# A change to a kernel

A Trainium2 kernel in raw Bass. Each change is traced through the code before it is run; then its result is given, and at the end why.

## The inputs

From the reference program:

~~~python
D_MODEL = 1024
BATCH = 1
SEQ = 256
DEPTH = 2
CHUNK = 64
Q_BLOCK = 128
P_DIM = 256
MLA_HEADS = 8
MLA_NOPE = 64
MLA_ROPE = 32
MLA_V = 64
Q_LORA = 256
KV_LORA = 256
ROPE_BASE = 10000.0
SB_HEADS = 8
SB_DIM = 64
FOX_HEADS = 16
FOX_DIM = 64
D_FF = ((-(-8 * D_MODEL // 3)) + 255) // 256 * 256
DEEPNORM_ALPHA = (2.0 * DEPTH) ** 0.25
DEEPNORM_BETA = (8.0 * DEPTH) ** -0.25
N_EVEN = (DEPTH + 1) // 2
N_ODD = DEPTH // 2
IN_A = Q_LORA + KV_LORA + MLA_ROPE
IN_B = 3 * SB_HEADS * SB_DIM
IN_C = 3 * FOX_HEADS * FOX_DIM + FOX_HEADS
MIX_A = MLA_HEADS * MLA_V + SB_HEADS * SB_DIM
MIX_C = FOX_HEADS * FOX_DIM
DEPTH_2 = 1
D_MIX = D_MODEL
RET_HEADS = 4
RET_DK = 128
RET_DV = 128
RET_CHUNK = 128
NSA_HEADS = 8
NSA_KV_GROUPS = 2
NSA_HPG = NSA_HEADS // NSA_KV_GROUPS
NSA_DH = 64
CMP_LEN = 32
CMP_STRIDE = 16
CMP_HID = 256
SEL_BLOCK = 64
SEL_TOPN = 16
WINDOW = 512
FORCED_SCORE = 1e9
ROPE_THETA = 10000.0
PEER_HEADS = 8
PEER_NKEYS = 128
PEER_TOPK = 16
PEER_DQ = 256
def setup_inputs(seed=0):
    out = dict(first_inputs(seed))
    for name, value in second_inputs(seed + 1).items():
        if name != "x":
            out[name + "_2"] = value
    return out
def setup_inputs(seed=0):
    import zlib
    import numpy as np
    out = dict(_drawn_inputs(seed))
    spreads = {}
    factors = {'a_q_norm': 8.0,
     'a_kv_norm': 8.0,
     'ple_b_gate': 8.0,
     'b_ada_2': 3.448,
     'g_norm_mix_2': 8.0,
     'pe_cmp_k_2': 8.0,
     'pe_cmp_v_2': 8.0,
     'w_cmp_k1_2': 3.569,
     'b_cmp_k1_2': 8.0,
     'w_cmp_k2_2': 3.546,
     'b_cmp_v1_2': 40.966,
     'g_norm_ffn_2': 7.647,
     'g_norm_final_2': 7.789}
    for name, (base, spread) in spreads.items():
        noise = np.random.default_rng([zlib.crc32(name.encode()), seed]).standard_normal(out[name].shape)
        drawn = base * np.exp(spread * noise) if base else spread * noise
        out[name] = __import__('jax').numpy.asarray(drawn.astype(out[name].dtype))
    for name, factor in factors.items():
        out[name] = (out[name] * factor).astype(out[name].dtype)
    return out
~~~

## The kernel

This version passes the check below. Parts that the changes do not touch are left out, as marked.

~~~python
from contextlib import ExitStack
import numpy as np
import concourse.bass as bass
from concourse import mybir
F32 = mybir.dt.float32
F32R = mybir.dt.float32r
U32 = mybir.dt.uint32
ALU = mybir.AluOpType
ACT = mybir.ActivationFunctionType
AX = mybir.AxisListType
ENG = mybir.EngineType
P = 128
S = 256
NT = S // P
D = 1024
KD = D // P
HALF = 512
F = 2816
KF = F // P
ALPHA = 4.0 ** 0.25
NH = 8
DH = 64
FOXH = 16
CHUNK = 64
NOPE, ROPE = 64, 32
QKD = NOPE + ROPE
RH, RDK = 4, 128
NCB = (S - 32) // 16 + 1
# ... lines 29 to 32 left out
LEAD = 32
# ... lines 34 to 37 left out
BIG = 1.0e30
TINY = float(np.finfo(np.float32).tiny)
KEEP = {}
# ... lines 41 to 57 left out
class Lane:
    def __init__(self, nc, engine, name):
        self.e, self.sem, self.n, self.seen = engine, nc.alloc_semaphore(f"{name}_done"), 0, {}
    def did(self, instruction):
        instruction.then_inc(self.sem, 1)
        self.n += 1
        return (self.sem, self.n)
    def wait(self, *results):
        for r in results:
            if r is None:
                continue
            sem, value = r
            if self.seen.get(id(sem), 0) < value:
                self.e.wait_ge(sem, value)
                self.seen[id(sem)] = value
def build(nc, a, out):
# ... lines 74 to 76 left out
    T, C, V, G = pe.e, act.e, dve.e, pool.e
    lanes = (pe, act, dve, pool)
    base = ExitStack()
    def barrier(who=lanes):
        for lane in who:
            lane.wait(*[(o.sem, o.n) for o in lanes if o.n], used_to_now())
    def release():
        barrier((act, dve, pool))
    def sb(stack, name, shape, dt=F32):
        return stack.enter_context(nc.sbuf_tensor(name, shape, dt))
    def load(engine, dst, src, name):
        sem = nc.alloc_semaphore(f"ld_{name}")
        engine.dma_start(dst, src).then_inc(sem, 16)
        return (sem, 16)
    bank = [base.enter_context(nc.psum_tensor(f"bank{i}", [P, HALF], F32))[:, :] for i in range(8)]
# ... lines 92 to 94 left out
    xh = sb(base, "xh", [P, KD, S], F32R)
    xl = sb(base, "xl", [P, KD, S], F32R)
# ... lines 97 to 99 left out
    mod = sb(base, "mod", [P, 6 * KD])
    gains = sb(base, "gains", [P, 2 * KD])
    nhalf = sb(base, "nhalf", [P, 4])
    ident = keep[:, slice(*KEEP["ident"])]
    iota = keep[:, slice(*KEEP["iota"])]
    ones = keep[:, slice(*KEEP["ones"])]
    def vcol(name, k=0, n=1):
        return vec[:, VEC[name][0] + k:VEC[name][0] + k + n]
# ... lines 108 to 113 left out
    def load_piece(slot, q):
        src = stream[bass.ds(q, 1)].rearrange("a p n -> (a p) n")
        sp.dma_start(ring[slot][:, :], src).then_inc(landed[slot], 16)
# ... lines 117 to 128 left out
    def split(q, i=None, low=V):
# ... lines 130 to 134 left out
        C.activation(wh[q % AHEAD][:, :], ring[slot][:, :], ACT.Copy).then_inc(s_high, 1)
        low.wait_ge(s_high, s + (q + 1))
        low.tensor_tensor(wl[q % AHEAD][:, :], ring[slot][:, :], wh[q % AHEAD][:, :],
                          ALU.subtract).then_inc(s_low, 1)
    def piece_ops(q, s, products):
        T.wait_ge(s_low, s + (q + 1))
        products(wh[q % AHEAD], wl[q % AHEAD]).then_inc(s_used, 1)
    def step(products, low=V):
        q = pos["q"]
        piece_ops(q, 0, products)
        if q + AHEAD < pieces:
            split(q + AHEAD, low=low)
        pos["q"] = q + 1
        ada_step()
        return (s_used, q + 1)
    def mm3(o, left, right, start, stop):
        T.matmul(o, left[0], right[0], start=start, stop=False, skip_group_check=True)
        T.matmul(o, left[0], right[1], start=False, stop=False, skip_group_check=True)
        return T.matmul(o, left[1], right[0], start=False, stop=stop, skip_group_check=True)
    operand = {"ready": []}
    def need_x(k):
        if operand["ready"]:
            pe.wait(operand["ready"][k // 2])
    def project(left, nk, dst, width=HALF, need=None):
        per = PIECE // width
        for k0 in range(0, nk, per):
            def products(h, l, k0=k0):
                for kk in range(min(per, nk - k0)):
                    k = k0 + kk
                    if left[0] is xh:
                        need_x(k)
                    if need:
                        need(k)
                    for t in range(NT):
                        ts = slice(t * P, (t + 1) * P)
                        last = mm3(dst[t], (left[0][:, k, ts], left[1][:, k, ts]),
                                   (h[:, kk * width:(kk + 1) * width], l[:, kk * width:(kk + 1) * width]),
                                   k == 0, k == nk - 1)
                return last
            done = step(products)
        return done
    def feature_piece(dst, low=V):
        def products(h, l):
            for k in range(KD):
                need_x(k)
                last = mm3(dst, (h[:, k * P:(k + 1) * P], l[:, k * P:(k + 1) * P]),
                           (xh[:, k, :], xl[:, k, :]), k == 0, k == KD - 1)
            return last
        return step(products, low)
    ada = {"next": None, "turn": 0, "every": 2}
    def ada_step():
# ... lines 186 to 189 left out
        if n < 6 * KD:
            act.wait(ada["done"][n - 2] if n >= 2 else None)
            C.dma_start(ada["tile"][n % 2][:, :], a["w_ada"][n]).then_inc(ada["sem"][n % 2], 16)
        if n >= 1:
            m = n - 1
            t = ada["tile"][m % 2]
            dve.wait((ada["sem"][m % 2], 16 * (m // 2 + 1)), ada["cond"])
            ada["done"].append(dve.did(V.tensor_tensor_reduce(
                out=t[:, :], in0=t[:, :], in1=ada["silu_c"][:, :], scale=1.0, scalar=0.0,
                op0=ALU.mult, op1=ALU.add, accum_out=mod[:, m:m + 1])))
        ada["next"] = n + 1
    def turn(src, dst_banks, ready):
        out = []
        for j in range(KD // 2):
            pe.wait(*ready[j])
# ... lines 205 to 211 left out
    def split_banks(banks, turned, gain=None, bias=None, tmp=None):
        operand["ready"] = []
        highs = []
        for j in range(len(banks) + 1):
            if j < len(banks):
                if gain is None:
                    act.wait(turned[j])
                    src = banks[j][:, :].rearrange("p (a t) -> p a t", a=2)
                else:
                    k = 2 * j
                    dve.wait(turned[j])
                    g = dve.did(V.tensor_scalar(tmp[:, k, :], banks[j][:, 0:S], gain(k), bias(k), ALU.mult, ALU.add))
                    act.wait(g)
                    g = act.did(C.activation(tmp[:, k + 1, :], banks[j][:, S:2 * S], ACT.Identity, bias=bias(k + 1),
                                             scale=gain(k + 1)))
                    act.wait(g)
                    src = tmp[:, k:k + 2, :]
                highs.append((act.did(C.activation(xh[:, 2 * j:2 * j + 2, :], src, ACT.Copy)), src))
            if j > 0:
                i = j - 1
                hi, src = highs[i]
                dve.wait(hi)
                operand["ready"].append(dve.did(V.tensor_tensor(xl[:, 2 * i:2 * i + 2, :], src, xh[:, 2 * i:2 * i + 2, :],
                                                                ALU.subtract)))
# ... lines 236 to 240 left out
    def name(s):
        uid[0] += 1
        return f"{s}_{uid[0]}"
    def residual_and_stats(z, st, g, y, scale, banks):
        dve.wait(y)
        gs = slice(g * HALF, (g + 1) * HALF)
        for t in range(NT):
            m = dve.did(V.scalar_tensor_tensor(z[:, t, gs], x[:, t, gs], scale, banks[t][:, :], ALU.mult, ALU.add))
        dve.wait(m)
        for t in range(NT):
            s = dve.did(V.bn_stats(st[:, t, g, :], z[:, t, gs]))
        return s
    def layer_norm_into_x(z, st, stats_done, g, b, rows, scope):
# ... lines 254 to 265 left out
        normed = []
# ... lines 267 to 271 left out
        turned = turn(z, bank[4:8], [normed] * 4)
        for t in range(NT):
            pool.wait(normed[t])
            m = pool.did(G.tensor_tensor(x[:, t, :], z[:, t, :], rows[0], ALU.mult))
            pool.wait(m)
            xd = pool.did(G.tensor_tensor(x[:, t, :], x[:, t, :], rows[1], ALU.add))
        lo = split_banks(bank[4:8], turned, lambda k: vcol(g, k), lambda k: vcol(b, k), tmp)
        return lo, xd
    def rope(dst, src, cos, sin, h, d, scope_tiles, ready, free=None):
# ... lines 281 to 287 left out
        dve.wait(*ready, free)
# ... lines 289 to 293 left out
    def values(o_banks, col, dv, w, v):
        T.matmul(o_banks[0][:, col:col + dv], w[:, 0:P], v[0], start=True, stop=True, skip_group_check=True)
        T.matmul(o_banks[1][:, col:col + dv], w[:, P:2 * P], v[0], start=True, stop=False, skip_group_check=True)
        return T.matmul(o_banks[1][:, col:col + dv], w[:, 2 * P:3 * P], v[1], start=False, stop=True,
                        skip_group_check=True)
    def head_region(b, h):
        return b[(h % 2) * DH:(h % 2 + 1) * DH, (h // 2 % 2) * S:(h // 2 % 2 + 1) * S]
    def values_T(o, w, v, first=True, last=True):
        T.matmul(o, v[0], w[:, 0:S], start=first, stop=False, skip_group_check=True)
        return T.matmul(o[:, P:S], v[1], w[:, S:384], start=False, stop=last, skip_group_check=True)
    def new_operand():
        operand["ready"] = [None] * (KD // 2)
    def deliver(j, b, done):
        src = b[:, :].rearrange("p (a t) -> p a t", a=2)
        act.wait(done)
        hi = act.did(C.activation(xh[:, 2 * j:2 * j + 2, :], src, ACT.Copy))
        dve.wait(hi)
        operand["ready"][j] = dve.did(V.tensor_tensor(xl[:, 2 * j:2 * j + 2, :], src, xh[:, 2 * j:2 * j + 2, :],
                                                      ALU.subtract))
    def softmax_heads(units, mask, scale, base, ready, opened_by=None):
        n = name("sm")
        scope = ExitStack()
        sc = [sb(scope, f"{n}_s{i}", [P, 384]) for i in range(3)]
        pr = [sb(scope, f"{n}_p{i}", [P, 384]) for i in range(4)]
        pt = [sb(scope, f"{n}_t{i}", [P, 384]) for i in range(2)]
        nm = sb(scope, f"{n}_m", [P, len(units), NT])
        sums = sb(scope, f"{n}_sum", [P, len(units), NT])
        rec = sb(scope, f"{n}_rec", [P, len(units), NT])
        masked, expd, normed, turned, moved, valued = {}, {}, {}, {}, {}, {}
        pe.wait(*ready)
        for st in range(len(units) + 4):
# ... lines 325 to 328 left out
            if u < len(units):
                _, q, k, v, extra, gate, _, _ = units[u]
                b = bank[u % 3]
                pe.wait(masked.get(u - 3))
                ex = extra is not None
# ... lines 334 to 339 left out
                scored = pe.did(last)
                dve.wait(scored, expd.get(u - 3))
                masked[u] = dve.did(V.scalar_tensor_tensor(sc[u % 3][:, :], b[:, 0:384], scale, mask,
                                                           ALU.mult, ALU.add))
                dve.wait(masked[u])
                V.tensor_reduce(nm[:, u, 0:1], sc[u % 3][:, 0:P], AX.X, ALU.max, negate=True)
                mx = dve.did(V.tensor_reduce(nm[:, u, 1:2], sc[u % 3][:, P:384], AX.X, ALU.max, negate=True))
                act.wait(mx, turned.get(u - 4))
                C.activation(pr[u % 4][:, 0:P], sc[u % 3][:, 0:P], ACT.Exp, bias=nm[:, u, 0:1],
                             accum_out=sums[:, u, 0:1])
                expd[u] = act.did(C.activation(pr[u % 4][:, P:384], sc[u % 3][:, P:384], ACT.Exp,
                                               bias=nm[:, u, 1:2], accum_out=sums[:, u, 1:2]))
            u = st - 1
            if 0 <= u < len(units):
                gate = units[u][5]
                dve.wait(expd[u])
# ... lines 356 to 361 left out
                pool.wait(m, expd[u])
                dve.wait(m)
                normed[u] = [
                    dve.did(V.tensor_scalar(pr[u % 4][:, 0:P], pr[u % 4][:, 0:P], rec[:, u, 0:1], None, ALU.mult)),
                    pool.did(G.tensor_scalar(pr[u % 4][:, P:384], pr[u % 4][:, P:384], rec[:, u, 1:2], None, ALU.mult))]
            u = st - 3
            if 0 <= u < len(units):
                b = bank[3 + u % 2]
                pe.wait(*normed[u], moved.get(u - 2))
                for c in range(3):
                    last = T.transpose(b[:, c * P:(c + 1) * P], pr[u % 4][:, c * P:(c + 1) * P], ident)
                turned[u] = pe.did(last)
                lane = dve if u % 2 else act
                lane.wait(turned[u], valued.get(u - 2))
                if u % 2:
                    moved[u] = dve.did(V.tensor_copy(pt[u % 2][:, :], b[:, 0:384]))
                else:
                    moved[u] = act.did(C.activation(pt[u % 2][:, :], b[:, 0:384], ACT.Copy))
            u = st - 4
            if 0 <= u < len(units):
                h, _, _, v, _, _, first, last_of_head = units[u]
                b = bank[5 + h // 4 % 2]
                pe.wait(moved[u])
                if h % 4 == 0 and first and h >= 8:
                    pe.wait(operand["ready"][base // 2 + h // 4 - 2])
                valued[u] = pe.did(values_T(head_region(b, h), pt[u % 2], v, first and not opened_by, last_of_head))
                if h % 4 == 3 and last_of_head:
# ... lines 389 to 394 stand in the diff
            b = banks[j % len(banks)]
            pe.wait(*ready, done.get(j - len(banks)))
            for kk in range(2):
                for t in range(NT):
                    s = src[2 * j + kk](t)
                    last = T.transpose(b[0:s.shape[1], kk * S + t * P:kk * S + (t + 1) * P], s, ident)
            tr = pe.did(last)
            rows = s.shape[1]
            act.wait(tr)
            done[j] = act.did(C.activation(dst[0:rows, 2 * j:2 * j + 2, :],
                                           b[0:rows, :].rearrange("p (a t) -> p a t", a=2), ACT.Copy,
                                           scale=scale))
        return done[len(src) // 2 - 1]
    early = ExitStack()
    con = sb(early, "con", [P, EARLY["_size"]])
    def cst(nm_, lo=0, n=None):
        b0, e0 = EARLY[nm_]
        return con[:, b0 + lo:(e0 if n is None else b0 + lo + n)]
    layers = ExitStack()
    rows = sb(layers, "rows", [P, 5, D])
    ada["tile"] = [sb(layers, f"ada{i}", [P, D]) for i in range(2)]
    ada["sem"] = [nc.alloc_semaphore(f"ada_landed{i}") for i in range(2)]
    ada["silu_c"] = sb(layers, "silu_c", [P, D])
    ada["done"] = []
# ... lines 419 to 421 left out
    for j in range(KD // 2):
        js = slice(2 * j, 2 * j + 2)
        act.wait(ld_xt[j])
        hi = act.did(C.activation(xh[:, js, :], xt_f[:, js, :], ACT.Copy))
        dve.wait(hi)
        operand["ready"].append(dve.did(V.tensor_tensor(xl[:, js, :], xt_f[:, js, :], xh[:, js, :], ALU.subtract)))
# ... lines 428 to 431 left out
    def load_behind(used, dst, src, nm_):
        G.wait_ge(s_used, used)
        return load(G, dst, src, nm_)
    ld_con = load_behind(1, con[:, :], a["early"], "early")
    ld_x = load_behind(3, x[:, :, :], a["x_tm"], "x_tm")
    later = {}
    def mixer_a():
        scope = ExitStack()
        sbv = sb(scope, "sb_v", [P, NT, HALF])
        va = sb(scope, "va", [P, NT, HALF])
        qT = sb(scope, "qa_T", [P, NH, S])
        kT = sb(scope, "ka_T", [P, NH, S])
        sqT = sb(scope, "sbq_T", [P, NH // 2, S])
        skT = sb(scope, "sbk_T", [P, NH // 2, S])
        heads_scope, scope = scope, ExitStack()
# ... lines 447 to 450 left out
        ss = sb(scope, "c_ss", [P, 2 * NT])
# ... lines 452 to 461 left out
        for lane in lanes:
            lane.wait(ld_keep, ld_con, ld_vec, half_set)
# ... lines 464 to 474 left out
        normed = []
# ... lines 476 to 482 left out
        for dst, b in ((sbq, bank[4:6]), (sbk, bank[6:8]), (sbv, bank[4:6])):
# ... lines 484 to 489 left out
            if dst is sbq:
                q_out = c
                turned = []
                for j in range(2):
                    pe.wait(*normed)
# ... lines 495 to 500 left out
                for k in range(4):
                    dve.wait(turned[k // 2])
# ... lines 503 to 507 left out
                lo = dve.did(V.tensor_tensor(cl[:, :, :], cT[:, :, :], ch[:, :, :], ALU.subtract))
# ... lines 509 to 514 left out
        for t in range(NT):
            rd, _ = rope(kr_t[:, t:t + 1, :], bank[3][:, t * ROPE:(t + 1) * ROPE].rearrange("p (h d) -> p h d", h=1),
# ... lines 517 to 527 left out
        for t in range(NT):
            rd, _ = rope(qa[:, t, :, NOPE:QKD], bank[4 + t][:, 0:256].rearrange("p (h d) -> p h d", h=NH),
# ... lines 530 to 540 left out
        barrier()
        q1 = pair_turn(qT, [lambda t, h=h: qa[:, t, h, :] for h in range(NH)], [], bank[0:2])
        k1 = pair_turn(kT, [lambda t, h=h: ka[:, t, h, :] for h in range(NH)], [], bank[2:4])
        q2 = pair_turn(sqT, [lambda t, m=m: sbq[:, t, m * P:(m + 1) * P] for m in range(4)], [], bank[4:6], DH ** -0.5)
        k2 = pair_turn(skT, [lambda t, m=m: sbk[:, t, m * P:(m + 1) * P] for m in range(4)], [], bank[6:8])
        barrier()
        scope.close()
        scope = ExitStack()
# ... lines 549 to 558 left out
        spz, cum, left, valued, ex, ln = {}, {}, {}, {}, {}, {}
        pe.wait((act.sem, act.n), (dve.sem, dve.n), (pool.sem, pool.n))
        for h in range(NH):
            b = bank[h]
            rs = slice((h % 2) * DH, (h % 2) * DH + DH)
            T.matmul(b[:, 0:S], skT[rs, h // 2, 0:P], sqT[rs, h // 2, :], start=True, stop=False,
                     skip_group_check=True)
# ... lines 566 to 568 left out
            ab = act.did(C.activation(az[:, h, :], b[:, 0:384], ACT.Abs))
            act.wait(ab)
            ex[h] = act.did(C.activation(lz[:, h, :], az[:, h, :], ACT.Exp, scale=-1.0))
        for h0 in range(0, NH, 2):
            act.wait(ex[h0 + 1])
            ln[h0] = ln[h0 + 1] = act.did(C.activation(lz[:, h0:h0 + 2, :], lz[:, h0:h0 + 2, :], ACT.Ln, bias=1.0))
        for st in range(NH + 1):
            h = st
            if h < NH:
                dve.wait(ln[h])
                s1 = dve.did(V.scalar_tensor_tensor(az[:, h, :], bank[h][:, 0:384], 0.0, lz[:, h, :], ALU.max, ALU.add))
                dve.wait(s1)
                spz[h] = dve.did(V.tensor_tensor(lz[:, h, :], az[:, h, :], cst("past_neg"), ALU.mult))
                b = bank[h]
                pe.wait(spz[h])
                T.matmul(b[:, 0:384], cst("suffix"), lz[:, h, :], start=False, stop=False, skip_group_check=True)
                cum[h] = pe.did(T.matmul(b[:, P:S], ones, lz[:, h, S:384], start=False, stop=True,
                                      skip_group_check=True))
            h = st - 1
            if h >= 0:
                dve.wait(cum[h])
                left[h] = dve.did(V.scalar_tensor_tensor(az[:, h, :], bank[h][:, 0:384], 0.0, cst("past_add"),
                                                         ALU.min, ALU.add))
                act.wait(left[h], valued.get(h - 2))
                used = act.did(C.activation(wz[h % 2][:, :], az[:, h, :], ACT.Exp))
                pe.wait(used)
                valued[h] = pe.did(values_T(head_region(bank[h // 4 * 4], h), wz[h % 2],
                                            [sbv[:, s, h * DH:(h + 1) * DH] for s in range(2)]))
                if h % 4 == 3:
                    deliver(2 + h // 4, bank[h // 4 * 4], valued[h])
# ... lines 599 to 655 stand in the diff
        sg = [sb(scope, f"silu{layer}_{i}", [P, S]) for i in range(3)]
        hf = [sb(scope, f"h_full{layer}_{i}", [P, S]) for i in range(3)]
        s_silu = nc.alloc_semaphore(f"silu_done{layer}")
        s_gate = nc.alloc_semaphore(f"gate_steps{layer}")
        q0 = pos["q"]
        def tile(u, i):
            n3 = 0 if i is None else i * 3
            s = 0 if i is None else i * BODY
            q = q0 + 2 * u
            ga, gb = bank[u % 3], bank[3 + u % 3]
            for piece, g in ((0, ga), (1, gb)):
                if piece == 0:
                    if i is not None or u >= 3:
                        T.wait_ge(s_gate, 3 * n3 + 3 * (u - 3) + 1 if i is not None else 3 * (u - 3) + 1)
                def products(h, l, g=g):
                    for k in range(KD):
                        if i is None:
                            need_x(k)
                        last = mm3(g[:, 0:S], (h[:, k * P:(k + 1) * P], l[:, k * P:(k + 1) * P]),
                                   (xh[:, k, :], xl[:, k, :]), k == 0, k == KD - 1)
                    return last
                piece_ops(q + piece, s, products)
# ... lines 678 to 696 left out
            V.tensor_tensor(lrow, hf[u % 3][:, :], hrow, ALU.subtract).then_inc(s_gate, 1)
# ... lines 698 to 705 left out
        sums = [bank[6], bank[7], bank[1], bank[4]]
        for g in range(2):
            y = project((hh, hl), KF, sums[2 * g:2 * g + 2],
                        need=lambda k: pe.wait((s_gate, 3 * max(k + 1, KF - 2))))
            done = residual_and_stats(z, st, g, y, ALPHA, sums[2 * g:2 * g + 2])
# ... lines 711 to 717 left out
    def ple(scope, layer, last_layer, loaded, x_done):
# ... lines 719 to 721 left out
        h = act.did(C.activation(phh[:, :, :], pf[:, :, :], ACT.Copy))
        dve.wait(h)
        p_ready = dve.did(V.tensor_tensor(pll[:, :, :], pf[:, :, :], phh[:, :, :], ALU.subtract))
        sig = {}
        for g in range(2):
            y = project((xh, xl), KD, bank[2 * g:2 * g + 2])
            gs = slice(g * HALF, (g + 1) * HALF)
            for t in range(NT):
                dve.wait(y)
                b = dve.did(V.tensor_tensor(u[:, t, gs], bank[2 * g + t][:, :], rows[:, 4, gs], ALU.add))
                act.wait(b)
                sig[t, g] = act.did(C.activation(u[:, t, gs], u[:, t, gs], ACT.Sigmoid))
        pe.wait(p_ready)
        done = []
        for g in range(2):
            y = project((phh, pll), 2, bank[4 + 2 * g:6 + 2 * g])
            gs = slice(g * HALF, (g + 1) * HALF)
            for t in range(NT):
                dve.wait(y, sig[t, g], x_done)
                m = dve.did(V.tensor_tensor(u[:, t, gs], u[:, t, gs], bank[4 + 2 * g + t][:, :], ALU.mult))
                lane = dve if g else pool
                lane.wait(m, x_done)
                done.append(lane.did(lane.e.tensor_tensor(x[:, t, gs], x[:, t, gs], u[:, t, gs], ALU.add)))
        if not last_layer:
            turned = turn(x, bank[0:4], [done[0:2], done[0:2], done[2:4], done[2:4]])
# ... lines 747 to 767 stand in the diff
        scope.close()
        ada["every"] = 2
        scope = ExitStack()
        z = sb(scope, f"z{layer}", [P, NT, D])
        st = sb(scope, f"stats{layer}", [P, NT, 2, 6])
        ple_operand = ple_load(scope, layer)
        sd = ffn(z, st, scope, layer, xd)
        lo, xd = layer_norm_into_x(z, st, sd, f"ln2_g{layer}", f"ln2_b{layer}", (rows[:, 2, :], rows[:, 3, :]), scope)
        if layer == 1:
            ada["every"] = 1
            while ada["next"] <= 6 * KD:
                ada_step()
            mb = dve.did(V.tensor_tensor(mod[:, :], mod[:, :], vcol("b_ada", 0, 6 * KD), ALU.add))
            dve.wait(mb)
            V.scalar_tensor_tensor(gains[:, 0:KD], mod[:, KD:2 * KD], 1.0, vcol("g_mix", 0, KD), ALU.add, ALU.mult)
            gd = dve.did(V.scalar_tensor_tensor(gains[:, KD:2 * KD], mod[:, 4 * KD:5 * KD], 1.0, vcol("g_ffn", 0, KD),
                                                ALU.add, ALU.mult))
            dve.wait(gd)
        ada["every"] = 0
        done = ple(scope, layer, layer == 1, ple_operand, xd)
        release()
        scope.close()
    barrier()
    layers.close()
    def rms_operand(scope, which, x_done, banks):
        n = name("rms")
        sq = sb(scope, f"{n}_sq", [P, NT, D])
        ss = sb(scope, f"{n}_ss", [P, NT])
        sv = sb(scope, f"{n}_sv", [P, NT])
        rr = sb(scope, f"{n}_rr", [P, NT])
        tmp = sb(scope, f"{n}_tmp", [P, KD, S])
        act.wait(*x_done)
        s = act.did(C.activation(sq[:, 0, :], x[:, 0, :], ACT.Square, accum_out=ss[:, 0:1]))
        dve.wait(*x_done)
        s2 = dve.did(V.tensor_tensor_reduce(out=sq[:, 1, :], in0=x[:, 1, :], in1=x[:, 1, :], scale=1.0, scalar=0.0,
                                            op0=ALU.mult, op1=ALU.add, accum_out=ss[:, 1:2]))
        dve.wait(s, s2)
        e = dve.did(V.tensor_scalar(sv[:, :], ss[:, :], 1.0 / D, 1e-6, ALU.mult, ALU.add))
# ... lines 806 to 808 left out
        normed = [act.did(C.activation(sq[:, 0, :], x[:, 0, :], ACT.Copy, scale=rr[:, 0:1])),
                  dve.did(V.tensor_scalar(sq[:, 1, :], x[:, 1, :], rr[:, 1:2], None, ALU.mult))]
        turned = turn(sq, banks, [normed] * 4)
# ... lines 812 to 826 left out
    scope = ExitStack()
# ... lines 828 to 830 left out
    scope = ExitStack()
# ... lines 832 to 834 left out
    inner = ExitStack()
# ... lines 836 to 852 left out
    for n, (dst, kind) in enumerate(((rq, "r"), (rk, "r"), (rv, None), (rg, "silu"), (nq, "n"))):
        b = bank[2 * (n % 3):2 * (n % 3) + 2]
        pe.wait(freed.get(n - 3))
# ... lines 856 to 901 left out
    kT = {n: sb(inner, f"kT_{n}", [P, 2, S]) for n in kdup}
# ... lines 903 to 907 left out
        last = T.transpose(bank[7][:, t * 32:t * 32 + 3 * NH], gt_f[:, t * P:(t + 1) * P], ident[0:3 * NH, 0:3 * NH])
# ... lines 909 to 918 left out
    taken = {}
    def retention_values():
        for h in range(RH):
            pe.wait(taken[h])
            done = pe.did(values(bank[5:7], h * RDK, RDK, att[h], [rv[:, s_, h * RDK:(h + 1) * RDK] for s_ in range(2)]))
# ... lines 924 to 929 left out
        dve.wait(done)
# ... lines 931 to 1000 left out
    for n, bias in (("vc", "b_cmp_v"), ("kc", "b_cmp_k")):
        pe.wait(wins_done[n])
        hidden = bank[7 if n == "vc" else 0]
        for k0 in range(0, 16, 4):
            def products(h, l, k0=k0, n=n, hidden=hidden):
                for kk in range(4):
                    k = k0 + kk
                    cs = slice(kk * CMPH, (kk + 1) * CMPH)
                    last = mm3(hidden[0:2 * NCB, 0:CMPH], (whole[n][:, k, :, :].rearrange("p g c -> p (g c)"),
                                                            whole_l[n][:, k, :, :].rearrange("p g c -> p (g c)")),
                               (h[:, cs], l[:, cs]), k == 0, k == 15)
                return last
# ... lines 1013 to 1024 left out
        for m in range(2):
            src = bank[7][:, S + m * 32:S + m * 32 + 2 * NCB].rearrange("p (g c) -> p g c", g=2)
# ... lines 1027 to 1065 left out
    pe.wait(*operand["ready"][0:2], kcd, vcd)
# ... lines 1067 to 1118 left out
    units = []
# ... lines 1120 to 1127 left out
    for g in range(2):
        gs = slice(g * HALF, (g + 1) * HALF)
        y = project((xh, xl), KD, bank[2 * g:2 * g + 2])
        for t in range(NT):
# ... lines 1132 to 1134 left out
            xd = dve.did(V.tensor_tensor(x[:, t, gs], x[:, t, gs], mix[:, t, gs], ALU.add))
    release()
    scope.close()
    scope = ExitStack()
# ... lines 1139 to 1143 left out
    WA = sb(peer, "weighted", [P, NE, S])
# ... lines 1145 to 1168 left out
    moved, scored, copied = {}, {}, {}
    for st in range(2 * PH + 1):
        ph = st
        if ph < 2 * PH:
            b = bank[ph % 2]
            pe.wait(moved.get(ph - 2))
            if ph == 0:
                G.wait_ge(s_low, pos["q"] + AHEAD)
            y = feature_piece(b[:, 0:S], low=G)
            act.wait(y, scored.get(ph - 2))
# ... lines 1179 to 1182 left out
        pe.wait(moved[ph], ld_keys, copied.get(ph - 2))
# ... lines 1184 to 1187 left out
        scored[ph] = pe.did(last)
        act.wait(scored[ph], top.get(ph - 2))
        copied[ph] = act.did(C.activation(sc1[ph % 2], b2[:, 0:S].rearrange("p (t n) -> p t n", t=NT), ACT.Copy))
        dve.wait(copied[ph])
# ... lines 1192 to 1204 left out
    pe.wait(*copied.values())
    def down(q, s, u, n, first=False):
        if not first:
            T.wait_ge(s_gelu, n + (u - 2))
        def products(h, l):
            for k in range(KD):
                last = mm3(bank[4 + u % 3][:, 0:S], (h[:, k * P:(k + 1) * P], l[:, k * P:(k + 1) * P]),
                           (xh[:, k, :], xl[:, k, :]), k == 0, k == KD - 1)
            return last
# ... lines 1214 to 1219 left out
        row = WA[:, u, :] if i is None else WA[:, bass.ds(n + u, 1), :].rearrange("p a t -> p (a t)")
# ... lines 1221 to 1226 left out
    q1 = q0 + LEAD
# ... lines 1228 to 1285 left out
    def turn_route(n_, src, ready, dst):
        pe.wait(ready)
# ... lines 1288 to 1297 left out
    scope = ExitStack()
    TB = 4
# ... lines 1300 to 1312 left out
    def route_group(u, i):
# ... lines 1314 to 1320 left out
        if i is not None:
            G.wait_ge(s_wp, n + (u - GROUPS + 1))
# ... lines 1323 to 1330 left out
        else:
            v = r * (GROUPS - 1)
            G.tensor_tensor(o_j[:, :, :], iota_b, j_b, ALU.subtract).then_inc(s_dj, 1)
# ... lines 1334 to 1336 left out
            C.activation(o_j[:, :, :], o_j[:, :, :], ACT.Relu, scale=-1.0, bias=1.0).then_inc(s_aj, 1)
# ... lines 1338 to 1344 left out
        for k in range(TB):
            last = T.matmul(b[:, k * P:(k + 1) * P], o_i[:, k, :], o_j[:, k, :], start=True, stop=True,
                            skip_group_check=True)
        last.then_inc(s_wp, 1)
    def copy_group(u, i):
# ... lines 1350 to 1354 left out
        C.activation(WA[:, LEAD:NE, toks], by_tile[:, LEAD:NE, :], ACT.Copy).then_inc(s_wc, 1)
    def multiply_lead(u, i):
        n = 0 if i is None else i * GROUPS
        tok = TB * u if i is None else i * (GROUPS * TB) + TB * u
        dst = WA[:, 0:LEAD, slice(tok, tok + TB) if i is None else bass.ds(tok, TB)]
# ... lines 1360 to 1376 left out
    for lane in lanes:
        lane.wait((s_wc, S // TB), (s_wm, S // TB))
    scope.close()
    scope = ExitStack()
# ... lines 1381 to 1393 left out
    def weigh(q, s, u, n, first=False):
# ... lines 1395 to 1401 left out
    def parts(u, n, used, s):
# ... lines 1403 to 1406 left out
        V.tensor_tensor(wal[u % 3][:, :], tile_row(u, n), wah[u % 3][:, :], ALU.subtract).then_inc(s_parts, 1)
    def up(q, s, u, n):
        T.wait_ge(s_parts, n * 2 + (2 * u + 2))
        plain = isinstance(n, int)
        def products(h, l):
            for t in range(NT):
                ts = slice(t * P, (t + 1) * P)
                for g in range(2):
                    gs = slice(g * HALF, (g + 1) * HALF)
                    last = mm3(bank[2 * g + t][:, :], (wah[u % 3][:, ts], wal[u % 3][:, ts]), (h[:, gs], l[:, gs]),
                               plain and u == 0, plain and u == NE - 1)
            return last
# ... lines 1419 to 1424 left out
        weigh(q, s, u, n, first=i is None and u < 3)
# ... lines 1426 to 1429 left out
    V.wait_ge(s_low, q1 + AHEAD)
# ... lines 1431 to 1457 left out
    G.wait_ge(s_low, pieces - RING + 1)
# ... lines 1459 to 1461 left out
    barrier()
    y = WA[:, 0:8, :].rearrange("p j t -> p (j t)").rearrange("p (t d) -> p t d", t=NT)
    ss, sv, rr = WA[:, 8, 0:NT], WA[:, 9, 0:NT], WA[:, 10, 0:NT]
    grow = ring[g_slot]
    for t in range(NT):
        for g in range(2):
# ... lines 1468 to 1471 left out
            xd = dve.did(V.tensor_tensor(x[:, t, gs], x[:, t, gs], y[:, t, gs], ALU.add))
# ... lines 1473 to 1486 left out
def constants():
# ... lines 1488 to 1500 left out
    causal = np.where(t[None, :] <= t[:, None], 0.0, -BIG)
# ... lines 1502 to 1511 left out
    cn, sn = rope_table(DH)
    parts = {"causal": token_major(causal), "chunked": token_major(chunked),
             "past_neg": key_major(np.where(past, -1.0, 0.0)), "past_add": key_major(np.where(past, 0.0, -BIG)),
             "suffix": (idx[:, None] >= idx[None, :]), "cos_a": ca, "sin_a": sa, "cos_r": cr, "sin_r": sr,
             "cos_n": cn, "sin_n": sn, "decay": np.concatenate(decay, 1),
             "cmp_add": np.where(seen, 0.0, -BIG), "cmp_01": seen}
    early = np.concatenate([parts[n] for n in EARLY if n != "_size"], 1).astype(np.float32)
    keep = np.concatenate([np.eye(P), np.broadcast_to(idx[None, :], (P, P)), np.ones((P, P))], 1).astype(np.float32)
    return keep, early
def two_tiles(w):
    k, n = w.shape
    return w.reshape(k // 256, 2, P, n // HALF, HALF).transpose(3, 0, 2, 1, 4).reshape(-1, P, PIECE)
def four_tiles(w):
    return w.reshape(-1, 4, P, 256).transpose(0, 2, 1, 3).reshape(-1, P, PIECE)
def eight_tiles(w):
    w = np.pad(w, ((0, 0), (0, -w.shape[1] % P)))
# ... lines 1528 to 1533 stand in the diff
    uq = g["a_w_uq"][0].reshape(256, NH, QKD)
    ukv = g["a_w_ukv"][0].reshape(256, NH, 128)
    uq_rope = np.pad(uq[:, :, NOPE:].reshape(2, P, 256).transpose(1, 0, 2).reshape(1, P, HALF), ((0, 0), (0, 0), (0, HALF)))
    def ffn(l):
        return [between(eight_tiles(g["ffn_w1"][l]), eight_tiles(g["ffn_w3"][l])), two_tiles(g["ffn_w2"][l]),
                two_tiles(g["ple_w_gate"][l]), two_tiles(g["ple_w_proj"][l])]
    kv = w2_in[:, 2560:3328].reshape(D, 6, P)
    down = g["peer_down_2"][0].reshape(NE, NE, KD, P).transpose(1, 3, 2, 0).reshape(NE, P, PIECE)
    up = g["peer_up_2"][0].reshape(NE, NE, D).transpose(1, 0, 2)
    experts = np.concatenate([down[:LEAD], between(down[LEAD:], up[:NE - LEAD]), up[NE - LEAD:]])
    seq = [two_tiles(a_in[:, :512]), eight_tiles(a_in[:, 512:544]), two_tiles(a_in[:, 544:]),
# ... lines 1545 to 1551 stand in the diff
           eight_tiles(g["w_peer_q_2"][0]), experts]
    stream = np.concatenate(seq)
    def col(v):
        return v.reshape(-1, P).T
    def pe2(v):
        return v.reshape(16, 2, DH).transpose(1, 2, 0).reshape(P, 16)
    vec = {"qkv_norm": np.concatenate([col(g["a_q_norm"][0]), col(g["a_kv_norm"][0])], 1),
           "g_mix": col(g["g_norm_mix_2"][0]), "g_ffn": col(g["g_norm_ffn_2"][0]), "b_ada": col(g["b_ada_2"][0]),
           "b_f": np.pad(g["c_b_f"][0], (0, P - FOXH)).reshape(P, 1), "b_cmp_k": col(g["b_cmp_k1_2"][0]),
           "b_cmp_v": col(g["b_cmp_v1_2"][0]), "pe_k": pe2(g["pe_cmp_k_2"][0]), "pe_v": pe2(g["pe_cmp_v_2"][0])}
    for l in range(2):
        for n in ("ln1_g", "ln1_b", "ln2_g", "ln2_b"):
            vec[f"{n}{l}"] = col(g[n][l])
    keep, early = constants()
    x = g["x"][0]
    k2, v2 = g["w_cmp_k2_2"][0], g["w_cmp_v2_2"][0]
    cmp2 = np.concatenate([k2, k2, v2], 1).reshape(2, P, P + DH).transpose(1, 0, 2)
    return {
        "stream": stream, "keep": keep, "early": early,
        "vec": np.concatenate([vec[n] for n in VEC if n != "_size"], 1),
        "x_tm": x.reshape(NT, P, D).transpose(1, 0, 2), "x_fm": x.T.reshape(KD, P, S).transpose(1, 0, 2),
# ... lines 1573 to 1589 left out
~~~

## The check

Each version is built for the chip and then run in the instruction-level simulator with its race detector on. The run must end, and the outputs must be finite and agree with the reference within bounds. A version can fail by a data race, a semaphore race, a deadlock, NaN or inf, wrong values, a read of memory that it has not written, or a refusal by the build. The simulator fills memory that was never written with NaN and refuses most reads of bytes that still belong to an earlier tile.

## Change 1, to the kernel above

~~~diff
--- before.py
+++ after.py
@@ -389,6 +389,76 @@
                     deliver(base // 2 + h // 4, b, valued[u])
         release()
         scope.close()
+    def softmax_stream(units, mask, scale, scores, turns, outs, taken, give, masked, fill):
+        n = name("ss")
+        scope = ExitStack()
+        sc = [sb(scope, f"{n}_s{i}", [P, 384]) for i in range(2)]
+        pr = [sb(scope, f"{n}_p{i}", [P, 384]) for i in range(3)]
+        pt = [sb(scope, f"{n}_t{i}", [P, 384]) for i in range(2)]
+        nm = sb(scope, f"{n}_m", [P, len(units), NT])
+        sums = sb(scope, f"{n}_sum", [P, len(units), NT])
+        rec = sb(scope, f"{n}_rec", [P, len(units), NT])
+        expd, normed, turned, moved, valued = {}, {}, {}, {}, {}
+        for st in range(len(units) + 3):
+            u = st
+            if u < len(units):
+                _, q, k, v, gate, _, _, ready = units[u]
+                b = scores[u % 2]
+                pe.wait(masked.get(u - 2), *ready())
+                T.matmul(b[:, 0:P], q[:, 0:P], k[:, 0:P], start=True, stop=True, skip_group_check=True)
+                scored = pe.did(T.matmul(b[:, P:3 * P], q[:, P:2 * P], k, start=True, stop=True,
+                                         skip_group_check=True))
+                dve.wait(scored, expd.get(u - 2))
+                masked[u] = dve.did(V.scalar_tensor_tensor(sc[u % 2][:, :], b[:, 0:384], scale, mask,
+                                                           ALU.mult, ALU.add))
+                V.wait_ge(*masked[u])
+                V.tensor_reduce(nm[:, u, 0:1], sc[u % 2][:, 0:P], AX.X, ALU.max, negate=True)
+                mx = dve.did(V.tensor_reduce(nm[:, u, 1:2], sc[u % 2][:, P:384], AX.X, ALU.max, negate=True))
+                act.wait(mx, turned.get(u - 3))
+                C.activation(pr[u % 3][:, 0:P], sc[u % 2][:, 0:P], ACT.Exp, bias=nm[:, u, 0:1],
+                             accum_out=sums[:, u, 0:1])
+                expd[u] = act.did(C.activation(pr[u % 3][:, P:384], sc[u % 2][:, P:384], ACT.Exp,
+                                               bias=nm[:, u, 1:2], accum_out=sums[:, u, 1:2]))
+            u = st - 1
+            if 0 <= u < len(units):
+                gate = units[u][4]
+                V.wait_ge(*expd[u])
+                m = dve.did(V.tensor_scalar(rec[:, u, :], sums[:, u, :], TINY, None, ALU.max))
+                V.wait_ge(*m)
+                m = dve.did(V.reciprocal(rec[:, u, :], rec[:, u, :]))
+                if gate is not None:
+                    V.wait_ge(*m)
+                    m = dve.did(V.tensor_tensor(rec[:, u, :], rec[:, u, :], gate, ALU.mult))
+                pool.wait(m, expd[u])
+                V.wait_ge(*m)
+                normed[u] = [
+                    dve.did(V.tensor_scalar(pr[u % 3][:, 0:P], pr[u % 3][:, 0:P], rec[:, u, 0:1], None, ALU.mult)),
+                    pool.did(G.tensor_scalar(pr[u % 3][:, P:384], pr[u % 3][:, P:384], rec[:, u, 1:2], None, ALU.mult))]
+            u = st - 2
+            if 0 <= u < len(units):
+                b = turns[u % 2]
+                pe.wait(*normed[u], moved.get(u - 2))
+                for c in range(3):
+                    last = T.transpose(b[:, c * P:(c + 1) * P], pr[u % 3][:, c * P:(c + 1) * P], ident)
+                turned[u] = pe.did(last)
+                lane = dve if u % 2 else act
+                lane.wait(turned[u], valued.get(u - 2))
+                if u % 2:
+                    moved[u] = dve.did(V.tensor_copy(pt[u % 2][:, :], b[:, 0:384]))
+                else:
+                    moved[u] = act.did(C.activation(pt[u % 2][:, :], b[:, 0:384], ACT.Copy))
+            u = st - 3
+            if 0 <= u < len(units):
+                h, _, _, v, _, first, last_of_head, _ = units[u]
+                b = outs[h // 4 % 2]
+                T.wait_ge(*moved[u])
+                if h % 4 == 0 and first:
+                    pe.wait(taken.get(h // 4 - 2))
+                valued[u] = pe.did(values_T(head_region(b, h), pt[u % 2], v, first, last_of_head))
+                if h % 4 == 3 and last_of_head:
+                    taken[h // 4] = give(h // 4, b, valued[u])
+            fill(st)
+        return scope
     def pair_turn(dst, src, ready, banks, scale=1.0):
         done = {}
         for j in range(len(src) // 2):
@@ -599,57 +669,120 @@
         release()
         scope.close()
         heads_scope.close()
-    def mixer_c():
+    def mixer_c(z, st):
         scope = ExitStack()
-        qT = sb(scope, "foxq_T", [P, 8, S])
-        kT = sb(scope, "foxk_T", [P, 8, S])
-        qkv = [sb(scope, f"fox_{n}", [P, NT, D]) for n in "qkv"]
+        qT = sb(scope, "foxq_T", [P, FOXH, S])
+        kT = sb(scope, "foxk_T", [P, FOXH, S])
+        vv = sb(scope, "fox_v", [P, NT, D])
         fz = sb(scope, "fox_f", [FOXH, S])
         fa = sb(scope, "fox_a", [FOXH, S])
         fe = sb(scope, "fox_e", [FOXH, S])
         fone = sb(scope, "fox_one", [FOXH, S])
         fcum = sb(scope, "fox_cum", [FOXH, S])
-        f = feature_piece(bank[6][:, 0:S])
+        qone = pool.did(G.memset(qT[DH:DH + 1, :, :], 1.0))
+        f = feature_piece(bank[5][:, 0:S])
         V.memset(fone[:, :], 1.0)
-        dve.wait(f)
-        z = dve.did(V.tensor_scalar(fz[:, :], bank[6][0:FOXH, 0:S], vcol("b_f")[0:FOXH, :], None, ALU.add))
-        dve.wait(z)
-        act.wait(z)
+        V.wait_ge(*f)
+        zf = dve.did(V.tensor_scalar(fz[:, :], bank[5][0:FOXH, 0:S], vcol("b_f")[0:FOXH, :], None, ALU.add))
+        V.wait_ge(*zf)
+        C.wait_ge(*zf)
         ab = act.did(C.activation(fa[:, :], fz[:, :], ACT.Abs))
-        act.wait(ab)
+        C.wait_ge(*ab)
         ex = act.did(C.activation(fe[:, :], fa[:, :], ACT.Exp, scale=-1.0))
-        act.wait(ex)
+        C.wait_ge(*ex)
         ln = act.did(C.activation(fe[:, :], fe[:, :], ACT.Ln, bias=1.0))
-        dve.wait(ln)
+        V.wait_ge(*ln)
         lf = dve.did(V.scalar_tensor_tensor(fz[:, :], fz[:, :], 0.0, fe[:, :], ALU.min, ALU.subtract))
-        dve.wait(lf)
+        V.wait_ge(*lf)
         cu = dve.did(V.tensor_tensor_scan(fcum[:, :], fone[:, :], fz[:, :], 0.0, ALU.mult, ALU.add))
-        dve.wait(cu)
+        V.wait_ge(*cu)
         cum = dve.did(V.tensor_scalar(fcum[:, :], fcum[:, :], -float(DH ** 0.5), None, ALU.mult))
-        out = {}
-        n = 0
-        for i in range(3):
-            for g in range(2):
-                b = bank[2 * (n % 3):2 * (n % 3) + 2]
-                pe.wait(out.get(n - 3))
-                y = project((xh, xl), KD, b)
-                act.wait(y)
+        G.wait_ge(*cum)
+        ld_cum = load(G, kT[DH:DH + 1, :, :], fcum[:, :], "fox_cum")
+        copied = {}
+        mh = sb(scope, "fox_mix_h", [P, KD, S], F32R)
+        ml = sb(scope, "fox_mix_l", [P, KD, S], F32R)
+        mixed, masked, split_mix = {}, {}, {}
+        def two_k(dst, j, left, need):
+            def products(h, l):
+                for kk in range(2):
+                    k = 2 * j + kk
+                    need(k)
+                    for t in range(NT):
+                        ts = slice(t * P, (t + 1) * P)
+                        last = mm3(dst[t], (left[0][:, k, ts], left[1][:, k, ts]),
+                                   (h[:, kk * HALF:(kk + 1) * HALF], l[:, kk * HALF:(kk + 1) * HALF]),
+                                   k == 0, k == KD - 1)
+                return last
+            return step(products)
+        def give(j, b, done):
+            src = b[:, :].rearrange("p (a t) -> p a t", a=2)
+            C.wait_ge(*done)
+            hi = act.did(C.activation(mh[:, 2 * j:2 * j + 2, :], src, ACT.Copy))
+            V.wait_ge(*hi)
+            return dve.did(V.tensor_tensor(ml[:, 2 * j:2 * j + 2, :], src, mh[:, 2 * j:2 * j + 2, :], ALU.subtract))
+        def v_piece(g, j):
+            b = bank[6:8]
+            if j == 0:
+                pe.wait(copied.get("k"), copied.get("q"))
+            y = two_k(b, j, (xh, xl), need_x)
+            if j == KD // 2 - 1:
+                C.wait_ge(*y)
                 for t in range(NT):
-                    out[n] = act.did(C.activation(qkv[i][:, t, g * HALF:(g + 1) * HALF], b[t][:, :], ACT.Copy))
-                n += 1
-        barrier()
-        q1 = pair_turn(qT, [lambda t, m=m: qkv[0][:, t, m * P:(m + 1) * P] for m in range(8)], [], bank[0:4])
-        k1 = pair_turn(kT, [lambda t, m=m: qkv[1][:, t, m * P:(m + 1) * P] for m in range(8)], [], bank[4:8])
-        barrier()
-        def heads_of(tile):
-            return lambda h: tile[(h % 2) * DH:(h % 2 + 1) * DH, h // 2, :]
-        q, k = heads_of(qT), heads_of(kT)
-        ada["every"] = 1
-        new_operand()
-        softmax_heads([(h, q(h), k(h), [qkv[2][:, s, h * DH:(h + 1) * DH] for s in range(2)],
-                        (ident[0:FOXH, h:h + 1].broadcast_to([FOXH, P]), fcum[:, :]), None, True, True)
-                       for h in range(FOXH)], cst("causal"), DH ** -0.5, 0, [q1, k1, cum])
+                    copied["v", g] = act.did(C.activation(vv[:, t, g * HALF:(g + 1) * HALF], b[t][:, :], ACT.Copy))
+        def head_piece(kind, m):
+            b, dst = (bank[6], qT) if kind == "q" else (bank[7], kT)
+            pe.wait(copied.get(kind), copied.get(("v", 0)), copied.get(("v", 1)))
+            y = feature_piece(b[:, 0:S])
+            C.wait_ge(*y)
+            for odd in range(2):
+                copied[kind] = copied[kind, 2 * m + odd] = act.did(
+                    C.activation(dst[0:DH, 2 * m + odd, :], b[odd * DH:(odd + 1) * DH, 0:S], ACT.Copy))
+        def out_piece(g, j):
+            b = bank[6:8] if g == 0 else bank[0:2]
+            if j == 0 and g == 0:
+                pe.wait(copied["q"], copied["k"])
+            if j == 0 and g == 1:
+                pe.wait(masked[FOXH - 2], masked[FOXH - 1])
+            mixed[g] = two_k(b, j, (mh, ml), lambda k: pe.wait(split_mix[k // 2]))
+        for j in range(KD // 2):
+            v_piece(0, j)
+        for m in range(2):
+            head_piece("q", m)
+            head_piece("k", m)
+        def fill(st):
+            if st == 0:
+                head_piece("q", 2)
+                head_piece("k", 2)
+            elif st < 3:
+                head_piece("qk"[st - 1], 3)
+            elif st < 7:
+                v_piece(1, st - 3)
+                if st == 6:
+                    head_piece("q", 4)
+            elif st < 13:
+                if st == 7:
+                    head_piece("k", 4)
+                    head_piece("q", 5)
+                else:
+                    head_piece("kq"[st % 2], (st + 3) // 2)
+            elif st < 16:
+                out_piece(0, st - 13)
+            else:
+                out_piece(1, st - 16)
+        units = [(h, qT[0:DH + 1, h, :], kT[0:DH + 1, h, :], [vv[:, s, h * DH:(h + 1) * DH] for s in range(2)],
+                  None, True, True,
+                  lambda h=h: (copied["q", h], copied["k", h], qone, ld_cum)) for h in range(FOXH)]
+        inner = softmax_stream(units, cst("causal"), DH ** -0.5, bank[0:2], bank[2:4], bank[4:6], split_mix, give,
+                               masked, fill)
+        out_piece(0, 3)
+        residual_and_stats(z, st, 0, mixed[0], ALPHA, bank[6:8])
+        out_piece(1, 3)
+        sd = residual_and_stats(z, st, 1, mixed[1], ALPHA, bank[0:2])
+        release()
+        inner.close()
         scope.close()
+        return sd
     def ffn(z, st, scope, layer, before):
         hh = sb(scope, f"h_high{layer}", [P, KF, S], F32R)
         hl = sb(scope, f"h_low{layer}", [P, KF, S], F32R)
@@ -747,21 +880,24 @@
             done = [split_banks(bank[0:4], turned)]
         return done
     ada["next"] = None
-    for layer, mixer in ((0, mixer_a), (1, mixer_c)):
+    for layer in range(2):
         if layer == 1:
             pool.wait((dve.sem, dve.n))
             later["rows"] = load(G, rows[:, :, :], a["rows1"].unsqueeze(0).broadcast_to([P, 5, D]), "rows1")
         if layer == 1:
             ada["every"] = 2
         scope = ExitStack()
-        mixer()
-        ada["every"] = 0 if layer == 0 else 2
         z = sb(scope, f"z_mix{layer}", [P, NT, D])
         st = sb(scope, f"stats_mix{layer}", [P, NT, 2, 6])
-        dve.wait(ld_x)
-        for g in range(2):
-            y = project((xh, xl), KD, bank[2 * g:2 * g + 2])
-            sd = residual_and_stats(z, st, g, y, ALPHA, bank[2 * g:2 * g + 2])
+        if layer == 1:
+            sd = mixer_c(z, st)
+        else:
+            mixer_a()
+            ada["every"] = 0
+            dve.wait(ld_x)
+            for g in range(2):
+                y = project((xh, xl), KD, bank[2 * g:2 * g + 2])
+                sd = residual_and_stats(z, st, g, y, ALPHA, bank[2 * g:2 * g + 2])
         pool.wait(later["rows"])
         dve.wait(later["rows"])
         lo, xd = layer_norm_into_x(z, st, sd, f"ln1_g{layer}", f"ln1_b{layer}", (rows[:, 0, :], rows[:, 1, :]), scope)
@@ -1528,6 +1664,12 @@
     return w.reshape(KD, P, -1, P).transpose(2, 1, 0, 3).reshape(-1, P, PIECE)
 def between(a, b):
     return np.stack([a, b], 1).reshape(-1, P, PIECE)
+def fox(w, w_out):
+    def heads(m):
+        return [eight_tiles(w[:, D * i + m * P:D * i + (m + 1) * P]) for i in range(2)]
+    v = [two_tiles(w[:, 2 * D + g * HALF:2 * D + (g + 1) * HALF]) for g in range(2)]
+    return [eight_tiles(w[:, 3 * D:]), v[0], *heads(0), *heads(1), *heads(2), *heads(3), v[1],
+            *heads(4), *heads(5), *heads(6), *heads(7), w_out[[0, 1, 2, 4, 5, 6, 3, 7]]]
 def layouts(i):
     g = {k: np.asarray(v) for k, v in i.items()}
     a_in, c_in, w2_in = g["a_w_in"][0], g["c_w_in"][0], g["w_in_2"][0]
@@ -1545,7 +1687,7 @@
            two_tiles(uq[:, :, :NOPE].reshape(256, 512)), uq_rope,
            two_tiles(ukv[:, :, :NOPE].reshape(256, 512)), two_tiles(ukv[:, :, NOPE:].reshape(256, 512)),
            two_tiles(g["a_w_out"][0]), *ffn(0),
-           eight_tiles(c_in[:, 3072:]), two_tiles(c_in[:, :3072]), two_tiles(g["c_w_out"][0]), *ffn(1),
+           *fox(c_in, two_tiles(g["c_w_out"][0])), *ffn(1),
            two_tiles(w2_in[:, :2560]), two_tiles(kv[:, [0, 2, 1, 3]].reshape(D, 512)),
            four_tiles(kv[:, [4, 5]].reshape(D, 256)), eight_tiles(w2_in[:, 3328:]),
            four_tiles(g["w_cmp_v1_2"][0]), four_tiles(g["w_cmp_k1_2"][0]), two_tiles(g["w_out_2"][0]),
~~~

### Trace

1. Hunks in order.
 - `softmax_stream` added: sc×2, pr×3, pt×2 of [P,384], plus nm, sums, rec; score, turn and out banks are passed in.
 - `mixer_c(z, st)` rewritten: qT/kT [P,16,S], vv, mh/ml, with row 64 carrying the forget bias. Banks are 5 (f), 6:8 (pieces), 0:2 (scores), 2:4 (turns), 4:6 (outs). A new DMA `fox_cum` uses a new semaphore.
 - Layer loop: z and st are allocated before both mixers, and layer 1 takes `sd` from the mixer.
 - `fox()` and the stream order in `layouts`.

2. Do the pieces still line up? Old count: 1 + 24 + 8 = 33. New: f 1, v[0] 4, heads 0..3 8, v[1] 4, heads 4..7 8, w_out 8, which is 33.
 Emission: f, `v_piece(0,0..3)`, q0 k0 q1 k1. Then st 0 gives q2 k2, st 1 q3, st 2 k3, st 3..6 `v_piece(1,0..3)` and q4, st 7 k4 q5. For `"kq"[st % 2], (st + 3) // 2`: st 8 k5, 9 q6, 10 k6, 11 q7, 12 k7. This equals the stream.
 `two_tiles` puts the half first, so index = 4g+j; `[0,1,2,4,5,6,3,7]` is g0 j0..2, g1 j0..2, g0 j3, g1 j3. The loop runs st 0..18, so 13..15 is `out_piece(0,0..2)`, 16..18 is `out_piece(1,0..2)`, then (0,3) and (1,3). It matches.

3. Are dictionary entries present when read? Unit u scores at st=u and needs `copied["q",u]`, `copied["k",u]`. Heads 0..3 precede the loop. Heads 4,5 come at st 0; 6,7 by st 2; 8,9 by st 7 (needed at 8); 10 by st 8; 12 by st 10; 14 by st 12. `split_mix[j]` is set at st 6, 10, 14, 18; `out_piece(0,2)` at st 15 needs index 2, set at 14, and the j=3 pieces come after st 18. `masked[15]` exists at st 15 and is read at 16. Each tuple has 8 fields and both unpackings take 8. No key is missing.

4. Score arithmetic. `qT[DH:DH+1]` is 1.0 and `kT[DH:DH+1]` holds fcum = -8·cum, with K = 65 rows from partition 0. The product adds fcum[h,s], the same term the old one-hot matmul gave. Features m·128+odd·64 go to head 2m+odd at partitions 0..63. The ACT copy reads PSUM partitions 64..127 and writes 0..63; both starts are quadrant starts. Both matmuls are closed groups on disjoint columns, and clearing bits leaves data, as the Trainium skill's PSUM page says.

5. Who writes row 64 before PE reads it? `qone` is a pool memset and `ld_cum` is a DMA issued after `G.wait_ge(*cum)`. Both are in `ready()`, waited by `pe.wait(masked.get(u - 2), *ready())`. Full 16 is awaited, so the data has landed. Rows 65..127 are never read because slices are `0:DH + 1`.
 DMA shapes: destination [1,16,256], source [16,256]; 4096 elements on each side in the same order. Whether the builder wants equal ranks cannot be read here. On the hardware side, the destination steps along one partition only and the source's partitions are its dim 0, so addressing is legal.

6. Bank 6/7 reuse. `v_piece(0,0)`: the last readers were DVE in `ple`, and need_x waits for a later DVE tick. `head_piece("q",0)` waits `("v",0)`, whose tick is the second copy (t=1); ACT is strict FIFO and the same counter covers t=0. `v_piece(1,0)` at st 3 waits the newest q and k copies. Groups in 6/7 span st 3..6 with no head piece inside; q4 follows j=3 and waits `("v",1)`. `out_piece(0,0)` waits the m=7 copies. The accumulation stays open to (0,3), with nothing else in 6/7.

7. Banks 0:2. Score u waits masked[u-2], the only reader. Before u=0, the splits of banks 0..3 in layer 0 have been waited through `need_x(7)`. `out_piece(1,0)` waits masked[14] and masked[15]. DVE then reads 6:8 for residual 0 while PE fills 0:2, which are different banks.

8. Banks 4:6. Bank 5 is read by DVE for zf; its first out write is h=4 at st 7, long after PE waited ld_cum, which follows zf. h=8 waits `taken[0]`, the subtract issued after the ACT copy finished; h=12 waits `taken[1]`. Two heads share quadrants, such as h=0 and h=2 on partitions 0..63: h=2's start clears bits, but h=0 has already received both its matmuls, so its sum stays.

9. SBUF rotation. sc[u%2] is rewritten after expd[u-2]. pr[u%3] is rewritten by ACT after turned[u-3], emitted at st=u-1, and that transpose waited both `normed` halves. pt[u%2] waits valued[u-2], emitted at st=u+1, while moved[u] is emitted at st=u+2. Turn banks wait moved[u-2]. rec goes DVE to pool by `pool.wait(m, expd[u])`, and DVE's own chains have `V.wait_ge(*m)`. vv half 0 is waited by PE in the first head piece; half 1 in q4 at st 6, before h=8's values at st 11.

10. Could waits form a cycle? Every printed new wait names an instruction emitted earlier. `step` emits PE's use of piece q before the split of q+AHEAD. ACT's `C.wait_ge(*y)` follows the PE piece. Emission order is therefore a valid execution for the printed lines. The slot waits inside `split` are left out and not altered. The direct `wait_ge` calls only wait for monotone counts.

11. Removed waits. The two `barrier()` calls around pair_turn go, replaced by the per-head copies in `ready()`. `dve.wait(ld_x)` stays for layer 0; in layer 1 x has been rewritten and the layer's `release()` made DVE wait on pool. xh/xl are no longer overwritten in the mixer, so late head pieces read valid operands; mh/ml reads wait `split_mix[k // 2]`. The next xh write waits a PE transpose issued after all pieces.
 ada stays at every 2, and the remainder is finished by `while ada["next"] <= 6 * KD`.

12. Space. mixer_c: 16+16+8+5+8+8 = 61 KiB, stream 10.5 KiB and small tiles, z 8 KiB, so about 80 KiB. The old peak was about 8+8+24+5+13.5 = 58.5. mixer_a now has z's 8 KiB underneath it as well. RING, AHEAD and EARLY are left out, so the total cannot be formed. Later, WA alone takes 128 KiB over the same base while `layers` (over 30 KiB) is closed, which suggests room. Closing order is inner, then scope, then the outer scope; it nests.

13. Weighing. No printed line yields a race, wrong order or missing key. The riskiest new access is PE's read of kT row 64 filled by DMA, closed by `copied["k", h], qone, ld_cum` in `ready()`. What remains is a build refusal from unseen space or from the DMA's unequal ranks; neither is shown. The forecast is a pass.

Verdict before the run: it passes the check (chance of passing: 77 in 100).

### Result

The version failed with a data race.

~~~text
RaceCondition: Single-core race (core 0)
READ(mod) without proper synchronization with prior op WRITE(mod) which is DVE instruction #749, but this READ is only synchronized with DVE instructions through #748.
Prior Instruction I-5566 : DVE TENSOR_TENSOR_REDUCE wait:S[ada_landed0]>=384 out=[dt.float32@ada0_set:[[1024, 128], [1, 1024]], dt.float32@mod_set+46:[[48, 128], [1, 1]]] in=[dt.float32@ada0_set:[[1024, 128], [1, 1024]], dt.float32@silu_c_set:[[1024, 128], [1, 1024]], 0, 1] isa_opcode=174 verify=True op_name=TENSOR_TENSOR_REDUCE rd1_en=True subdim=0 shape=CustomDveShape.TTSS imm2=0.0 row=1 perf_max=0 stateful=False 
Current Instruction I-5569 : DVE TensorTensor out=[dt.float32@mod_set:[[48, 128], [1, 48]]] in=[dt.float32@mod_set:[[48, 128], [1, 48]], dt.float32@vec_set+84:[[169, 128], [1, 48]]] op=AluOpType.add  update:S[dve_done]++1
~~~

## Trying a fix

The message says the add over `mod[:, 0:48]` (I-5569) reads column 46, written by DVE #749, while ordered only through #748. `ada_step` gives m=46 and m=47 no wait on earlier writes. Its DMA n=47 waits `ada["done"][45]`, and the m=47 reduce waits that DMA, so ordering reaches column 45 (#748); columns 46 and 47 stay open. `mb` follows the catch-up `while` with no wait. The change dropped `ada["every"] = 1` and `softmax_heads` from `mixer_c`; likely its left-out lines issued steps, so the last ones now fall in the `while`. A repair must make DVE wait for the newest reduce: `ada["done"][-1]` covers both columns through the in-order count. Waiting at the reader holds wherever the last step falls. The following `mb` and `gd` reads already have waits.

~~~diff
--- before.py
+++ after.py
@@ -914,4 +914,5 @@
             while ada["next"] <= 6 * KD:
                 ada_step()
+            dve.wait(ada["done"][-1])
             mb = dve.did(V.tensor_tensor(mod[:, :], mod[:, :], vcol("b_ada", 0, 6 * KD), ALU.add))
             dve.wait(mb)
~~~

The wait names an already emitted DVE reduce whose DMA waits only on earlier work, so it closes columns 46 and 47 without a cycle. No memory or piece count changes. The build accepted the version, and the race stands after the new mixer, so space and the DMA shapes are likely sound. What could still show is a later race or a value error that this stop hid; the later code is mostly unchanged, so a pass is likely. Chance of passing: 90 in 100.

The patched version passed the check.

The run confirms that one wait before `mb` removes the race, with values and space in order. It does not show why the tail ran late: steps inside `softmax_heads` are a guess at left-out lines. "no wait on earlier writes" is false: through its DMA the reduce of m waits for that of m-2. The patch cures the fault and gives up no part of the change; it was not run on a chip.

## Why change 1 failed

The Trainium skill's VectorE page states that the DRAIN does not make a same-engine read-after-write safe, so here the add at `mb` needs a wait or an explicit drain behind the last reduces, and a chip can read a stale `mod` column 47, which the reduce right before the add writes (not run). Before the change the columns were likely finished early enough for later self-waits of DVE, such as those in `residual_and_stats`, to cover the last write before `mb`. No wait at `mb` itself protected it.

The trace in hindsight. The forecast was wrong. Step 11 reached the place: "ada stays at every 2, and the remainder is finished by `while ada["next"] <= 6 * KD`." It took finishing the steps as enough and did not look at the line after the loop, although the same block has `dve.wait(mb)` and `dve.wait(gd)` for its other chains.

Counting advances would have raised the question. The 33 + 22 printed calls in layer 1 at every second one give about 27, or about 38 with layer 0's 22 ffn calls, while `ada["next"]` must pass 48. On these callers the loop runs and its last reduce is adjacent to the reader. The printed callers give the same count before the change, because the dropped `ada["every"] = 1` spanned `softmax_heads` and none of them. That makes left-out callers there likely, and was a reason to check the tail.

Step 10 weighed only cycles among waits, and step 13 ranked the DMA-filled row 64 as the riskiest access; neither revisited `mod`. Its sentence "No printed line yields a race" was false, since the printed `mb` line does. The patched version passed with the piece order, the bank rotation, the space and the `fox_cum` DMA unchanged.

To carry over. When a change alters the pace of background work that is spread over other steps, count how much is left for the catch-up loop, then check that its last write is waited for before the next read, even on the same engine.
